# A change to a kernel

A Trainium2 kernel in raw Bass. Each change is traced through the code before it is run; then its result is given, and at the end why.

## The inputs

From the reference program:

~~~python
D_MODEL = 1024
BATCH = 1
SEQ = 512
DEPTH = 1
CTX_LEN = 256
GRID_W = 64
F_GROUPS = 4
F_GROUP_DIM = 128
F_DIM = F_GROUPS * F_GROUP_DIM
NQK_HEADS = 4
NV_HEADS = 8
DK = 128
DV = 128
QK_DIM = NQK_HEADS * DK
V_DIM = NV_HEADS * DV
QKV_DIM = 2 * QK_DIM + V_DIM
CONV_K = 3
CHUNK = 64
BETA_OFF = QKV_DIM
A_OFF = BETA_OFF + 2 * NV_HEADS
GDN_IN_COLS = A_OFF + 2 * NV_HEADS
Z_OFF = GDN_IN_COLS
F_OFF = Z_OFF + V_DIM
GA_OFF = F_OFF + F_DIM
GB_OFF = GA_OFF + D_MODEL
IN_COLS = GB_OFF + D_MODEL
N_EXPERTS = 32
TOP_K = 4
D_EXPERT = D_MODEL
SWIGLU_ALPHA = 1.702
SWIGLU_LIMIT = 7.0
MOE_BLOCK = 128
EPS = 1e-6
DEPTH_2 = 2
HEAD_DIM = 64
NA_HEADS = 4
SW_HEADS = 6
SW_KV_HEADS = 2
AX_HEADS = 6
AX_KV_HEADS = 2
MIX_WIDTH = (NA_HEADS + SW_HEADS + AX_HEADS) * HEAD_DIM
NA_WIN_ROWS = 8
NA_WIN_COLS = 16
SW_RADIUS = 128
BLOCK = 128
T5_BUCKETS = 32
T5_MAX_DIST = 128
ROPE_THETA = 10000.0
FFN_HIDDEN = ((8 * D_MODEL + 3 * 256 - 1) // (3 * 256)) * 256
IN_WIDTH = sum(IN_SPLITS)
def setup_inputs(seed=0):
    out = dict(first_inputs(seed))
    for name, value in second_inputs(seed + 1).items():
        if name != "x":
            out[name + "_2"] = value
    return out
def setup_inputs(seed=0):
    import zlib
    import numpy as np
    out = dict(_drawn_inputs(seed))
    spreads = {}
    factors = {'ctx': 8.0,
     'c_ctx': 8.0,
     'norm1_g': 3.558,
     'gdn_norm_g': 5.773,
     'b_router': 5.091,
     'b_gate': 8.0,
     'b_up': 8.0,
     'b_down': 8.0,
     'g_attn_2': 8.0,
     'rpb_na_2': 7.161,
     'sink_sw_2': 8.0,
     't5_table_2': 8.0,
     'gq_ax_2': 8.0,
     'gk_ax_2': 8.0,
     'g_group_2': 8.0,
     'g_ffn_2': 8.0,
     'g_final_2': 5.451}
    for name, (base, spread) in spreads.items():
        noise = np.random.default_rng([zlib.crc32(name.encode()), seed]).standard_normal(out[name].shape)
        drawn = base * np.exp(spread * noise) if base else spread * noise
        out[name] = __import__('jax').numpy.asarray(drawn.astype(out[name].dtype))
    for name, factor in factors.items():
        out[name] = (out[name] * factor).astype(out[name].dtype)
    return out
~~~

## The kernel

This version passes the check below. Parts that the changes do not touch are left out, as marked.

~~~python
from contextlib import ExitStack
import math
import numpy as np
import concourse.bass as bass
from concourse import mybir
F32 = mybir.dt.float32
F32R = mybir.dt.float32r
I32 = mybir.dt.int32
U32 = mybir.dt.uint32
ACT = mybir.ActivationFunctionType
ALU = mybir.AluOpType
AX = mybir.AxisListType
P = 128
D = 1024
KD = D // P
SEQ = 512
NT = SEQ // P
CTX = 256
NC = CTX // P
GRID_W = 64
# ... lines 21 to 37 left out
HD = 64
NA_H, SW_H, AX_H, KV_H = 4, 6, 6, 2
# ... lines 40 to 47 left out
        self.hi, self.lo = hi, lo
# ... lines 49 to 53 left out
    nc.tensor.matmul(out, lhs.hi, rhs.hi, start=start, stop=False)
    nc.tensor.matmul(out, lhs.hi, rhs.lo, start=False, stop=False)
    return nc.tensor.matmul(out, lhs.lo, rhs.hi, start=False, stop=stop)
# ... lines 57 to 65 left out
class Stage:
    def __init__(self, nc, name, sems, rings=(), pool_dma=()):
        self.nc, self.name, self.sems, self.rings, self.pool_dma = nc, name, sems, rings, pool_dma
    def __enter__(self):
        self.stack = ExitStack()
        self.handles = []
        def sem(label):
            h = self.nc.alloc_semaphore(f"{self.name}_{label}", num=FIRST_SEM + len(self.handles))
            self.handles.append(h)
            return h
        made = {label: sem(label) for label in self.sems}
        for ring, n in self.rings:
            made[ring] = [sem(f"{ring}{i}") for i in range(n)]
        for label, n in self.pool_dma:
            made[label] = [self.nc.alloc_semaphore(f"{self.name}_{label}{i}") for i in range(n)]
            if n == 1:
                made[label] = made[label][0]
        self.s = made
        return self
    def sb(self, name, shape, dtype=F32):
        return place(self.nc, self.stack, f"{self.name}_{name}", shape, dtype)
    def block(self):
        self.blk = self.stack.enter_context(ExitStack())
        return self.blk.enter_context(self.nc.Block())
    def __exit__(self, *exc):
        if exc[0] is not None:
            return False
        self.blk.close()
        self.nc.all_engine_barrier(sems_to_clear=range(FIRST_SEM, FIRST_SEM + len(self.handles)))
        for h in self.handles:
            self.nc.release_semaphore(h)
        self.stack.close()
        return False
def front_stage(nc, g, I, C, uT, uTc, room, begin):
# ... lines 100 to 104 left out
    HALF, TW = KD // 2, 2 * P
# ... lines 106 to 112 left out
        rt = st.sb("rt", [P, NC + NT])
        rs = st.sb("rs", [P, NC + NT])
        junk = st.sb("junk", [P, D])
        WP = pair(st.sb, "WP", [P, RP, HK, BANK])
        flat = room.rearrange("p m t -> p (m t)")
# ... lines 118 to 161 left out
            def turn(r):
                for t in (2 * r, 2 * r + 1):
                    pe.wait_ge(s["xn"], t + 1)
                    for k in range(KD):
                        last = nc.tensor.transpose(column(r)[:, k, (t % 2) * P:(t % 2 + 1) * P], xn[:, t, k::KD], g.ident[:, :])
                last.then_inc(s["tr"], 1)
# ... lines 168 to 213 left out
            def high(r, h):
                act.wait_ge(s["fd" if h else "fa"], r + 1)
                nc.scalar.copy(parts[r][0].hi[half(r, h)], full[:, r % 2, h * HALF:(h + 1) * HALF, :]).then_inc(s["fh"], 1)
# ... lines 217 to 264 left out
                nc.vector.tensor_tensor(WP.lo[:, i % RP], raw[i % RAW], WP.hi[:, i % RP].bitcast(F32), ALU.subtract).then_inc(s["lo"], 1)
# ... lines 266 to 296 left out
        self.base = 0
    def at(self, W):
        self.W = W
# ... lines 300 to 310 left out
        self.sources, self.at, self.mod_at, self.mods = [], [], [], mods
        self.begun, self.pre = 0, 0
        for p, src in enumerate(pieces):
# ... lines 314 to 370 left out
        self.before = [sum(steps[:i]) for i in range(len(steps) + 1)]
# ... lines 372 to 444 left out
        self.rs = st.sb("nrs", [P, NT])
        self.bias = st.sb("nsb", [P, NT])
# ... lines 447 to 462 left out
    def reciprocal(self, dve, t):
        dve.wait_ge(self.s["nrt"], t + 1)
        self.nc.vector.reciprocal(self.rs[:, t:t + 1], self.g.root[:, t:t + 1]).then_inc(self.s["nrs"], 1)
        dve.wait_ge(self.s["nrs"], t + 1)
# ... lines 467 to 470 left out
class TileNorm(TileRoots):
    sems = TileRoots.sems + ["nxn", "ntr", "nfa", "nfd", "nhi", "nlo"]
    HALF = KD // 2
# ... lines 474 to 480 left out
    def low(self, t):
        return slice(None), slice(0, self.HALF), slice(t * P, (t + 1) * P)
    def high(self, t):
        return slice(None), slice(self.HALF, KD), slice(t * P, (t + 1) * P)
    def turn(self, pe, t):
        pe.wait_ge(self.s["nxn"], t + 1)
        if t >= 2:
            pe.wait_ge(self.s["nfa"], t - 1)
            pe.wait_ge(self.s["nfd"], t - 1)
        for n in range(KD):
            k = n // 2 + self.HALF * (n % 2)
            last = self.nc.tensor.transpose(self.column(t, k), self.xn[:, t % 2, k::KD], self.g.ident[:, :])
        last.then_inc(self.s["ntr"], 1)
# ... lines 494 to 520 left out
        for i, (at, part) in enumerate(((self.high(t), full[:, self.HALF:KD, :]), (self.low(t), full[:, 0:self.HALF, :]))):
# ... lines 522 to 546 left out
    def turn(self, pe, t):
        pass
# ... lines 549 to 837 left out
def qkv_stage(nc, g, I, uT, uTc, qkvT, scratch, W, taps):
    NM, R, RP, SL = QKV // P, 2, 3, 3
    NQ, NR = 2 * NQK, 2 * NQK
# ... lines 841 to 844 left out
    HALF = T // 2
# ... lines 846 to 858 left out
        flat = g.x[:, :, :].rearrange("p t d -> p (t d)")
        at = 0
        def part(n, rows=P):
# ... lines 862 to 872 left out
        mk = part(RB, SW_H)
# ... lines 874 to 876 left out
        rt = part(HALF, NR)
# ... lines 878 to 1169 left out
    PAIRS, W2, SIDE, HP = range(4), 2 * P, NV * P, P // 2
# ... lines 1171 to 1316 left out
            def turn(n, b):
                pe.wait_ge(s["L"], 16 * n + (16 if b else 8))
                if n > 1 and b >= 2:
                    pe.wait_ge(s["S"], 16 * (n - 2) + 4 * b + 4)
                if n and want(n - 1) and b >= 2:
                    pe.wait_ge(s["A2"], 4 * (n - 1 - NC) + 2 * (b - 1))
                for j in range(4):
                    last = nc.tensor.transpose(PS4[:, 2 * b + 1, j, :], L(n)[:, b, j, :], g.ident[:, :])
                last.then_inc(s["p0"], 1)
# ... lines 1326 to 1548 left out
def fourier_stage(nc, g, w_in, dft_feat, dft_seq, uT, FT, following, o, rows):
    with Stage(nc, "fft", ["cs", "cl", "rows", "hi", "lo", "mm", "half", "sg", "zero", "fold", "g", "ga", "o", "oh", "sq", "ss", "qe", "sm", "rt", "rc"], [("w", NG)]) as st:
        s = st.s
        W = st.sb("W", [P, NG, KD, P])
# ... lines 1553 to 1560 left out
        rt = st.sb("rt", [P, NT, NV])
        rc = st.sb("rc", [P, NT, NV])
        qe = st.sb("qe", [P, NT, NQK])
        flat = W[:, :, :, :].rearrange("p g k n -> p (g k n)")
# ... lines 1565 to 1625 left out
            def high(gr):
                act.wait_ge(s["o"], gr + 1)
                nc.scalar.copy(FT.hi[:, gr, :].rearrange("p (m e) -> p e m", e=2), g.PS[:, gr, :].rearrange("p (e m) -> p e m", e=2)).then_inc(s["oh"], 1)
# ... lines 1629 to 1663 left out
            def low(gr):
                dve.wait_ge(s["oh"], gr + 1)
                nc.vector.tensor_tensor(FT.lo[:, gr, :].rearrange("p (m e) -> p e m", e=2), g.PS[:, gr, :].rearrange("p (e m) -> p e m", e=2),
                                        FT.hi[:, gr, :].rearrange("p (m e) -> p e m", e=2).bitcast(F32), ALU.subtract)
            for gr in range(NG):
                dve.wait_ge(s["hi"], gr + 1)
                nc.vector.tensor_tensor(WP.lo[:, gr], W[:, gr], WP.hi[:, gr].bitcast(F32), ALU.subtract).then_inc(s["lo"], 1)
# ... lines 1671 to 1692 left out
def first_half(nc, g, I, C, scratch):
    def into(stack):
        return lambda name, shape, dtype=F32: place(nc, stack, name, shape, dtype)
    def halves(v, off=0):
# ... lines 1697 to 1705 left out
    with ExitStack() as big:
        uT = pair(into(big), "uT", [P, KD, SEQ])
        uT.base = nc.sbuf_base - 2 * KD * SEQ * 4
        g.qlen = into(big)("qlen", [P, NT, NQK])
        with ExitStack() as mid:
            sb = into(mid)
            g.cum = sb("cum", [P, 2, P])
            g.cols = sb("cols", [P, 5, NC + NT, 2 * NV])
# ... lines 1714 to 1717 left out
            with ExitStack() as m2:
                uTc = pair(into(m2), "uTc", [P, KD, CTX])
                uTc.base = nc.sbuf_base - 2 * KD * CTX * 4
                W = into(m2)("qkv_W", [P, 2, KD, 2 * P])
# ... lines 1722 to 1730 left out
            g.S = sb("S", [P, 2 * NV, DH])
# ... lines 1732 to 1776 left out
def shape_tables():
    i = np.arange(P)
    ident = np.eye(P, dtype=np.float32)
# ... lines 1780 to 1797 left out
    scale = 1.0 / np.sqrt(SEQ * P)
    even = 2 * np.pi * ((2 * i[:, None] * m[None, :]) % SEQ) / SEQ
    odd = 2 * np.pi * ((i[:, None] * (2 * m[None, :] + 1)) % SEQ) / SEQ
    turns = 1.0 - 2.0 * (m % 2)
# ... lines 1802 to 1805 left out
def common(nc, ctx, I):
    def sb(name, shape, dtype=F32):
        return place(nc, ctx, name, shape, dtype)
    g = Shared()
    g.PS = ctx.enter_context(nc.psum_tensor("PS", [P, 8, BANK], F32))
# ... lines 1811 to 1813 left out
    g.early = ctx.enter_context(nc.semaphore("qkv_begun"))
# ... lines 1815 to 1817 left out
    g.ident = sb("ident", [P, P])
    g.ones = sb("ones", [P, P])
    g.eps = sb("eps", [P, 1])
# ... lines 1821 to 1825 left out
    g.root = sb("root", [P, NT])
# ... lines 1827 to 1850 left out
def router_stage(nc, g, I, r, xrows, gain, shift):
    NS = NT * TOPK
    with Stage(nc, "rt", ["ldw", "ldc", "rs", "xn", "st", "tr", "ha", "hd", "mm", "lgT", "lt", "lg", "v8", "i8", "idf", "nv", "ex", "rc", "oh", "mask",
                          "pos", "nb", "sc", "dst", "pr", "sl", "slu", "int", "pf", "ob", "obt", "op", "tab", "cmp", "eid", "tre"]) as st:
        s = st.s
        rs = st.sb("rs", [P, NT])
# ... lines 1857 to 1878 left out
        base = st.sb("base", [P, NE])
# ... lines 1880 to 1983 left out
            nc.vector.tensor_tensor_scan(end[:, :], g.ones[:, 0:NE], nb[:, :], 0.0, ALU.mult, ALU.add).then_inc(s["sc"], 1)
            dve.wait_ge(s["sc"], 1)
            nc.vector.tensor_tensor(base[:, :], end[:, :], nb[:, :], ALU.subtract).then_inc(s["sc"], 1)
# ... lines 1987 to 2020 left out
def experts_stage(nc, g, I, r, xrows, ybuf, gain, shift):
    RAW, RP, STEP = 6, 4, 12
    with Stage(nc, "ex", ["tx", "xf", "xh", "xT", "gm", "um", "sg", "h", "act", "ta", "ah", "aT", "y", "yst", "icp", "step",
                          "hi", "used", "brow", "bz", "bh", "bl", "sel"], [("w", RAW), ("lo", RP)], [("xg", 1)]) as st:
        s = st.s
        W = st.sb("W", [P, RAW, 2, D])
# ... lines 2027 to 2044 left out
        tr = g.PS[:, 0:2, :].rearrange("p b (k n) -> p (b k) n", n=P)
# ... lines 2046 to 2050 left out
        def _(sp):
# ... lines 2052 to 2057 left out
            def bias(row, b, e):
# ... lines 2059 to 2227 left out
        def _(dve):
# ... lines 2229 to 2231 left out
                nc.vector.tensor_tensor(WP.lo[:, c % RP], W[:, c % RAW], WP.hi[:, c % RP].bitcast(F32), ALU.subtract).then_inc(s["lo"][c % RP], 1)
            def bias_lo(n):
                dve.wait_ge(s["bh"], n)
                low = slice(LO_ROW, LO_ROW + 2)
# ... lines 2236 to 2291 left out
def combine_stage(nc, g, I, r, ybuf, gate, gain, shift, dst, begin, ahead):
    N, R, HALF = NT * TOPK, (NT - 1) * TOPK, KD // 2
    PK = (TOPK - 1,) * (NT - 1) + (TOPK - 2,)
    before = [sum(PK[:t]) for t in range(NT)]
    HI2, LO2 = slice(NE, 2 * NE), slice(2 * NE, 3 * NE)
    with Stage(nc, "cb", ["ldb", "ldg", "wp", "wf", "w3", "wt", "wfh", "wfl", "bh", "bl", "dg", "acc", "row", "m", "v", "yg", "sq1", "rt1", "rs1", "sq2", "q2", "rt2", "rs2",
# ... lines 2298 to 2307 left out
        dg = st.sb("dg", [P, sum(PK), P])
        y = st.sb("y", [P, NT, D])
        ss = st.sb("ss", [P, 2, NT])
        rt = st.sb("rt", [P, 2, NT])
        rs = st.sb("rs", [P, 2, NT])
# ... lines 2313 to 2342 left out
        def _(pe):
            def bias(t):
                for h in range(2):
                    nc.tensor.matmul(sums(t)[:, h, :], wft[:, t * P:(t + 1) * P], bd3[:, h * BANK:(h + 1) * BANK], start=True, stop=False)
            def turn(t):
                pe.wait_ge(s["xn"], t + 1)
                for k in range(KD):
                    last = nc.tensor.transpose(column(t, k), xn[:, t % 2, k::KD], g.ident[:, :])
                last.then_inc(s["tr"], 1)
# ... lines 2352 to 2371 left out
        def _(act):
# ... lines 2373 to 2376 left out
            def high(t, h):
                nc.scalar.copy(dst.hi[half(t, h)], full[:, t % 2, h * HALF:(h + 1) * HALF, :]).then_inc(s["hi"], 1)
# ... lines 2379 to 2415 left out
                    nc.vector.tensor_scalar(dg[:, before[t] + k, :], g.ident[:, :], r.wk[:, t, k:k + 1], None, ALU.mult).then_inc(s["dg"], 1)
# ... lines 2417 to 2430 left out
                    nc.vector.tensor_tensor(dst.lo[half(t, h)], full[:, t % 2, h * HALF:(h + 1) * HALF, :], dst.hi[half(t, h)].bitcast(F32), ALU.subtract).then_inc(s["lo"], 1)
# ... lines 2432 to 2477 left out
    def sb(name, shape, dtype=F32):
        return place(nc, right, name, shape, dtype, side="right")
# ... lines 2480 to 2490 left out
SW_OFF = 3 * NA_H * HD
AX_OFF = SW_OFF + (SW_H + 2 * KV_H) * HD
SCALE = HD ** -0.5
RB = 512
NA_WIN_R, NA_WIN_C = 8, 16
NDR = 2 * NA_WIN_R - 2
class AxialNorm(Side):
    sems = ["xsq", "xss", "xrt", "xrc", "xn", "xgn", "xr", "xo"]
    FIRST = 10
    NH = AX_H + KV_H
    def __init__(self, nc, g, pj, vv):
        self.nc, self.g, self.vv = nc, g, vv
# ... lines 2503 to 2508 left out
        self.rt = st.sb("xrt", [P, NT, NH])
# ... lines 2510 to 2528 left out
    def dve(self, dve, p):
# ... lines 2530 to 2534 left out
        if p == self.FIRST + 1:
            dve.wait_ge(s["xrt"], 1)
            nc.vector.reciprocal(self.rc[:, :, :], self.rt[:, :, :]).then_inc(s["xrc"], 1)
# ... lines 2538 to 2540 left out
    def tile(self, dve, t):
        nc, s, x, tmp, gg, NH = self.nc, self.s, self.x, self.tmp, self.gg, self.NH
        nc.vector.tensor_tensor(x[:, t], x[:, t], self.rc[:, t, :, None].to_broadcast([P, NH, HD]), ALU.mult).then_inc(s["xn"], 1)
        dve.wait_ge(s["xn"], t + 1)
        nc.vector.tensor_tensor(x[:, t, 0:AX_H], x[:, t, 0:AX_H], gg[:, 0:1, :].to_broadcast([P, AX_H, HD]), ALU.mult).then_inc(s["xgn"], 1)
        nc.vector.tensor_tensor(x[:, t, AX_H:], x[:, t, AX_H:], gg[:, 1:2, :].to_broadcast([P, KV_H, HD]), ALU.mult).then_inc(s["xgn"], 1)
# ... lines 2547 to 2560 left out
        nc.vector.tensor_tensor(x1, tmp[:, 0], tmp[:, 1], ALU.subtract).then_inc(s["xo"], 1)
        nc.vector.tensor_tensor(x2, tmp[:, 2], tmp[:, 3], ALU.add).then_inc(s["xo"], 1)
def load_tables(nc, g, sp, rep_dram, sw_dram):
    L = 2 * NA_WIN_R - 1
    for h in range(NA_H):
        for rl in range(2):
            src = bass.AP(rep_dram.tensor, (h * L + 1 - rl) * P + GRID_W - 1, [[NA_H * L * P - 1, GRID_W], [P, NDR], [1, GRID_W]])
            sp.dma_start(g.natab[rl * GRID_W:(rl + 1) * GRID_W, h], src).then_inc(g.tables, 16)
    sp.dma_start(g.swtab[:, :, :], bass.AP(sw_dram.tensor, P - 1, [[SW_H * RB - 1, P], [RB, SW_H], [1, 3 * P]])).then_inc(g.tables, 16)
TABLE_LOADS = 2 * NA_H + 1
HEADS = NA_H + SW_H + AX_H
KEYS = NA_H + 2 * KV_H
PAIRS = HEADS // 2
GROUPS = ((0, NA_H // 2, NA_H * HD), (NA_H // 2, (NA_H + SW_H) // 2, SW_H * HD), ((NA_H + SW_H) // 2, PAIRS, AX_H * HD))
# ... lines 2575 to 2586 left out
def key_of(hh):
    if hh < NA_H:
        return hh
    if hh < NA_H + SW_H:
        return NA_H + (hh - NA_H) // 3
    return NA_H + KV_H + (hh - NA_H - SW_H) // 3
VALUES = 1024
def value_at(i):
    if i < NA_H:
        return (0, 128, 192, 320)[i]
    return 448 + 320 * ((i - NA_H) // KV_H) + 128 * ((i - NA_H) % KV_H)
def attention_stage(nc, g, name, pj, qs, ks, vv, landed, mk, sk, small, gg, hT, following, first):
# ... lines 2599 to 2610 stand in the diff
                       pj[:, :, VN:VN + NA_H * HD].rearrange("p t (a b d) -> p t a b d", b=2, d=HD)[:, :, :, j, :]))
    for j, off in enumerate((VS, VA)):
        vparts.append((lambda v, j=j: v[:, :, 448 + 320 * j:704 + 320 * j].rearrange("p t (a x) -> p t a x", x=2 * HD)[:, :, :, 0:HD],
                       pj[:, :, off:off + KV_H * HD].rearrange("p t (a d) -> p t a d", d=HD)))
    def keys(n):
        hh, t = divmod(n, NT)
# ... lines 2617 to 2619 left out
    def is_sw(n):
        return NA_H <= n // NT < NA_H + SW_H
# ... lines 2622 to 2627 left out
    def column_step(n, after):
        for j0, j1, width in GROUPS[:2]:
            at = n - (8 * j1 + 8) - after
            if at >= 0 and at % 2 == 0 and at // 2 < j1 - j0:
# ... lines 2632 to 2646 stand in the diff
            k0, k1 = keys(n)
            return sc[:, n % 4, AT:AT + (k1 - k0) * P]
        def columns(j):
            return room.ycol[:, j, :]
        def squares(j):
            return room.ysq[:, j % 2, :]
        @blk.sync
        def _(sp):
            sp.wait_ge(g.tables, landed)
            sp.wait_ge(s["bs"], (NA_H + SW_H) * NT)
# ... lines 2657 to 2675 stand in the diff
                    pool.wait_ge(s["ex"], n - 3)
                    nc.gpsimd.tensor_copy(sc[:, n % 4, AT - 1:AT], nk[:, h:h + 1]).then_inc(s["sk"], 1)
# ... lines 2678 to 2683 stand in the diff
                        at = (slice(None), a, 2 - a, slice(a * P, (a + 1) * P))
                        nc.gpsimd.memset(pT.hi[at].bitcast(F32), 0.0)
                        nc.gpsimd.memset(pT.lo[at].bitcast(F32), 0.0).then_inc(s["zf"], 1)
            pool.wait_ge(s["hd"], 2 * NA_H + 2)
# ... lines 2688 to 2700 stand in the diff
                    pe.wait_ge(s["dg"], q + 1)
                    nc.tensor.matmul(g.PS[:, 7, :], g.ones[:, :], rs, start=True, stop=True).then_inc(s["bc"], 1)
                m = n + 1
                if m < N:
                    hh, t = divmod(m, NT)
# ... lines 2706 to 2720 stand in the diff
                        last = nc.tensor.transpose(g.PS[:, 3 + m % 2, k * P:(k + 1) * P], sc[:, m % 4, AT + k * P:AT + (k + 1) * P], g.ident[:, :])
                    last.then_inc(s["tr"], 1)
                hf, late = divmod(n - 6, 2)
                if 0 <= hf < 2 * HEADS:
                    hh, a = divmod(hf, 2)
                    j, b = divmod(hh, 2)
                    sw = NA_H <= hh < NA_H + SW_H
# ... lines 2728 to 2733 stand in the diff
                        if b == 0 and a == 0 and j >= 2:
                            pe.wait_ge(s["y"], 2 * (j - 1))
                        if hh == NA_H:
                            pe.wait_ge(s["zf"], a + 1)
                    at = value_at(key_of(hh)) - HD * b
                    for k in over[2 * late:2 * late + 2]:
                        last = matmul3(nc, g.PS[:, 5 + j % 2, 2 * P * a:2 * P * (a + 1)], Pair(vv.hi[:, k, at:at + P], vv.lo[:, k, at:at + P]),
                                       pT[:, a, k, :], b == 0 and a == 0 and k == 0, b == 1 and a == 1 and k == NT - 1)
                    if late:
                        last.then_inc(s["hd"], 1)
                j, at = divmod(n - 16, 8)
# ... lines 2745 to 2750 stand in the diff
                        last = nc.tensor.matmul(g.PS[:, 7, :], g.ones[:, :], squares(j), start=j == GROUPS[q][0], stop=j == GROUPS[q][1] - 1)
                    else:
                        for t in range(NT):
                            last = nc.tensor.matmul(g.PS[:, 7, t:t + 1], squares(j)[:, t * P:(t + 1) * P], g.ones[:, 0:1],
                                                    start=t == 0 and j == GROUPS[q][0], stop=t == NT - 1 and j == GROUPS[q][1] - 1)
# ... lines 2756 to 2770 stand in the diff
                    hh, t = divmod(m, NT)
                    k0, k1 = keys(m)
                    act.wait_ge(s["tr"], m + 1)
                    if m % 2 == 0 and m >= 4:
# ... lines 2775 to 2780 stand in the diff
                    at = sc[:, n % 4, AT - 1 if is_sw(n) else AT:AT + (k1 - k0) * P]
                    if is_sw(n):
                        act.wait_ge(s["sk"], n - NA_H * NT + 1)
                    nc.scalar.activation(at, at, ACT.Exp, scale=-1.0, bias=mn[:, n:n + 1], accum_out=den[:, n:n + 1]).then_inc(s["ex"], 1)
                j, at = divmod(n - 14, 8)
                if at == 0 and 0 <= j < PAIRS:
                    act.wait_ge(s["hd"], 4 * j + 4)
                    if j >= 2:
                        act.wait_ge(s["ss"], j - 1)
                    nc.scalar.mul(columns(j), g.PS[:, 5 + j % 2, :], gg[:, j:j + 1]).then_inc(s["y"], 1)
                    nc.scalar.activation(squares(j), g.PS[:, 5 + j % 2, :], ACT.Square).then_inc(s["y"], 1)
                q = group_step(n, 1)
                if q is not None:
                    act.wait_ge(s["ss"], GROUPS[q][1])
                    if q:
                        act.wait_ge(s["dg"], q)
                    nc.scalar.activation(room.root, g.PS[:, 7, 0:NT], ACT.Sqrt, bias=g.eps[:, 0:1], scale=1.0 / GROUPS[q][2]).then_inc(s["rt"], 1)
                k = column_step(n, 4)
                if k is not None:
                    act.wait_ge(s["fu"], k + 1)
                    nc.scalar.copy(hT.hi[:, k, :], columns(k)).then_inc(s["hh"], 1)
        @blk.vector
# ... lines 2803 to 2818 stand in the diff
                    k0, k1 = keys(n)
                    w = (k1 - k0) * P
                    if hh < NA_H:
# ... lines 2822 to 2829 stand in the diff
                        start = nk[:, hh - NA_H:hh - NA_H + 1]
                    else:
# ... lines 2832 to 2849 stand in the diff
                    nc.vector.reciprocal(rd[:, m:m + 1], den[:, m:m + 1]).then_inc(s["rd"], 1)
                m = n - 4
                if 0 <= m < N:
                    hh, t = divmod(m, NT)
                    k0, k1 = keys(m)
                    at = (slice(None), t // 2, slice(k0, k1), slice((t % 2) * P, (t % 2 + 1) * P))
                    dve.wait_ge(s["ph"], m + 1)
                    view = g.PS[:, 3 + m % 2, 0:(k1 - k0) * P].rearrange("p (k c) -> p k c", c=P)
                    nc.vector.tensor_tensor(pT.lo[at], view, pT.hi[at].bitcast(F32), ALU.subtract).then_inc(s["pl"], 1)
                q = group_step(n, 2)
                if q is not None:
                    dve.wait_ge(s["rt"], q + 1)
                    nc.vector.reciprocal(room.root, room.root).then_inc(s["rs"], 1)
                    dve.wait_ge(s["rs"], q + 1)
                    if q:
                        dve.wait_ge(s["bc"], q)
                    nc.vector.tensor_tensor(rs.rearrange("p (t n) -> p t n", n=P), g.ident[:, None, :].to_broadcast([P, NT, P]),
                                            room.root[:, :, None].to_broadcast([P, NT, P]), ALU.mult).then_inc(s["dg"], 1)
                k = column_step(n, 3)
                if k is not None:
                    dve.wait_ge(s["bc"], 1 + (k >= GROUPS[1][0]))
                    dve.wait_ge(s["y"], 2 * k + 1)
                    nc.vector.tensor_tensor(columns(k), columns(k), g.PS[:, 7, :], ALU.mult).then_inc(s["fu"], 1)
                k = column_step(n, 5)
                if k is not None:
                    dve.wait_ge(s["hh"], k + 1)
                    nc.vector.tensor_tensor(hT.lo[:, k, :], columns(k), hT.hi[:, k, :].bitcast(F32), ALU.subtract)
class LateGroup(Side):
    sems = ["lrt", "lrs", "lfu", "lhh", "llo"]
    def __init__(self, nc, g, pj, hT):
        self.nc, self.g, self.hT = nc, g, hT
        self.room = LateGroup.room(pj)
        self.cols = range(GROUPS[2][0], GROUPS[2][1])
    @staticmethod
# ... lines 2884 to 2895 stand in the diff
    def tiles(self, st):
        self.s = st.s
    def pe(self, pe, p):
        if p in (1, 2):
            pe.wait_ge(self.s["llo"], len(self.cols) if p == 2 else 1)
    def act(self, act, p):
        nc, g, s = self.nc, self.g, self.s
        if p == 0:
            nc.scalar.activation(self.room.rs, g.PS[:, 7, :], ACT.Sqrt, bias=g.eps[:, 0:1], scale=1.0 / GROUPS[2][2]).then_inc(s["lrt"], 1)
        if p == 3:
            for i, k in enumerate(self.cols):
                act.wait_ge(s["lfu"], i + 1)
                nc.scalar.copy(self.hT.hi[:, k, :], self.room.ycol[:, k, :]).then_inc(s["lhh"], 1)
    def dve(self, dve, p):
        nc, s, room = self.nc, self.s, self.room
        if p == 1:
            dve.wait_ge(s["lrt"], 1)
            nc.vector.reciprocal(room.rs, room.rs).then_inc(s["lrs"], 1)
            dve.wait_ge(s["lrs"], 1)
            for k in self.cols:
                nc.vector.tensor_tensor(room.ycol[:, k, :], room.ycol[:, k, :], room.rs, ALU.mult).then_inc(s["lfu"], 1)
        if p == 2:
            for i, k in enumerate(self.cols):
                dve.wait_ge(s["lhh"], i + 1)
                nc.vector.tensor_tensor(self.hT.lo[:, k, :], room.ycol[:, k, :], self.hT.hi[:, k, :].bitcast(F32), ALU.subtract).then_inc(s["llo"], 1)
def ffn_up_pieces(w_gu):
    gv = w_gu.rearrange("(p k) (u n) -> p k u n", k=KD, u=2)
    return [gv[:, :, u, m * P:(m + 1) * P] for m in range(MF) for u in range(2)]
def one_by_one(p):
    u, at = divmod(p, 6)
    return min(7 * KD, KD * u + min(KD, 2 * at + 2))
def ffn_up_stage(nc, g, name, hT, ha, stream, following, acc, first):
# ... lines 2928 to 2930 left out
    with Stage(nc, name, ["hi", "done", "gu", "sl", "ha", "hh", "hl"] + (mods.sems if mods else [])) as st:
# ... lines 2932 to 2959 left out
        def _(act):
            for m in range(MF + 1):
# ... lines 2962 to 2969 left out
                if m:
# ... lines 2971 to 2975 left out
                    nc.scalar.copy(ha.hi[:, m - 1, :], sl[:, :]).then_inc(s["hh"], 1)
        @blk.vector
        def _(dve):
            for m in range(MF + 1):
                if m < MF:
                    for p in (2 * m, 2 * m + 1):
                        n = stream.at[p]
                        if p >= pre:
                            w = split(p)
                            dve.wait_ge(s["hi"], p + 1 - pre)
                            nc.vector.tensor_tensor(w.lo, ring.slot(n, stream.sources[n]), w.hi.bitcast(F32), ALU.subtract).then_inc(s["done"], 1)
# ... lines 2987 to 3003 left out
    st = Shared()
    rest = ModUnits(nc, g, [(g.mods[1], u) for u in (3, 4)]) if l == 0 else None
    wi = columns(I["w_in_2"][l].rearrange("(p k) n -> p k n", k=KD), IN2)
    st.pj = Stream(linear_pieces([wi[c] for c in PJ_ORDER], KD), rest, lambda p: min(2 * KD, -(-2 * KD * p // 13)))
    st.wo = Stream(linear_pieces(columns(I["w_o_2"][l].rearrange("(k p) n -> p k n", p=P), D), KD))
    st.fu = Stream(ffn_up_pieces(I["w_gu_2"][l]), ModUnits(nc, g, [(g.mods[1], 5)] + [(following, u) for u in range(6)]) if following else None, one_by_one)
    st.fd = Stream(linear_pieces(columns(I["w_down_2"][l].rearrange("(m p) n -> p m n", p=P), D), MF))
    return st
def layer(nc, g, I, l, scratch, streams, r, right, firsts, hT, out, first):
# ... lines 3013 to 3018 left out
    def at(name):
        return I[name][l:l + 1]
    def vec(name):
        return I[name][l]
    with ExitStack() as ctx:
        def sb(name, shape, stack=ctx):
            return place(nc, stack, named(name), shape)
# ... lines 3026 to 3029 left out
        with ExitStack() as att:
            def part(name, shape, dtype):
# ... lines 3032 to 3034 left out
            mk = sb("lmk", [P, GRID_W], att)
            small = (sb("lnk", [P, SW_H], att), sb("lzero", [P, 1], att))
            pj = sb("lpj", [P, NT, IN2], att)
            vv = pair(part, named("lvv"), [P, NT, VALUES])
            g.behind = nc.sbuf_base
            if l:
                firsts.enter_context(nc.sbuf_tensor(named("lpf_room"), [P, 2, 2, BANK], F32))
# ... lines 3042 to 3051 left out
            flat = g.ring.W[:, :, :].rearrange("p s n -> p (s n)")
# ... lines 3053 to 3060 left out
            with nc.sbuf_tensor(named("lqs"), [P, HEADS, SEQ], F32R) as qs:
                attention_stage(nc, g, named("at"), pj, qs, hT, vv, 16 * TABLE_LOADS * (l + 1), mk, sk, small, gg, hT, mine.wo, first)
            flat = pj[:, :, :].rearrange("p t n -> p (t n)")
# ... lines 3064 to 3069 left out
        base = nc.sbuf_base - 2 * MF * SEQ * 4
# ... lines 3071 to 3085 left out
def second_block(nc, g, I, scratch, out, r, right, firsts):
    with ExitStack() as ctx:
        g.ring.at(place(nc, ctx, "ringb", [P, RING, PIECE]))
        streams = [layer_streams(nc, g, I, l) for l in range(LAYERS)]
        hT = pair(lambda n, shape, dtype: place(nc, ctx, n, shape, dtype), "lhT", [P, KD, SEQ])
# ... lines 3091 to 3118 left out
def build_program(nc, I, out):
    def dram(name, shape, dtype=F32):
        return nc.dram_tensor(name, shape, dtype, kind="Internal").ap()
# ... lines 3122 to 3130 left out
    with ExitStack() as ctx:
        g = common(nc, ctx, I)
        C = g.gates[:, 0:NC, :]
# ... lines 3134 to 3153 left out
    I = {k[3:]: nc.dram_tensor(k, v.shape, _mybir.dt.from_np(v.dtype), kind="ExternalInput").ap() for k, v in arrays.items()}
# ... lines 3155 to 3158 left out
~~~

## The check

Each version is built for the chip and then run in the instruction-level simulator with its race detector on. The run must end, and the outputs must be finite and agree with the reference within bounds. A version can fail by a data race, a semaphore race, a deadlock, NaN or inf, wrong values, a read of memory that it has not written, or a refusal by the build. The simulator fills memory that was never written with NaN and refuses most reads of bytes that still belong to an earlier tile.

## Change 1, to the kernel above

~~~diff
--- before.py
+++ after.py
@@ -2599,12 +2599,17 @@
     N = HEADS * NT
     SLOT, AT = SEQ + 4, 4
     VN, VS, VA = 2 * NA_H * HD, SW_OFF + (SW_H + KV_H) * HD, AX_OFF + (AX_H + KV_H) * HD
-    DUP = 6
     cols = []
     for i in range(KEYS):
         cols.append(("k", i))
         cols += [("q", hh) for hh in range(HEADS) if key_of(hh) == i]
-    C = len(cols)
+    C, FIRST = len(cols), 2 * NA_H
+    bank = list(range(FIRST)) + [5, 6, 7, 3, 4, 5, 6, 7] + [6, 7] * 4
+    turned = {}
+    for c in range(FIRST, C):
+        turned.setdefault(-1 if c == FIRST else c - FIRST - 2, []).append(c)
+    before = [max([p for p in range(c) if bank[p] == bank[c]], default=None) for c in range(C)]
+    last_in = {b: max(c for c in range(C) if bank[c] == b) for b in range(8)}
     vparts = []
     for j in range(2):
         vparts.append((lambda v, j=j: v[:, :, 0:384].rearrange("p t (a x) -> p t a x", x=192)[:, :, :, 2 * HD * j:2 * HD * j + HD],
@@ -2632,15 +2637,19 @@
                 return j0 + at // 2
         return None
     LAST = 8 * PAIRS + 9
-    with Stage(nc, name, ["two", "ct", "ch", "cl", "vh", "vl", "vd", "neg", "mk", "mp", "ah",
+    qs_base = nc.sbuf_base - HEADS * SEQ * 4
+    with Stage(nc, name, ["two", "ct", "ch", "cl", "vh", "vl", "vd", "neg", "mk", "ah",
                           "sk", "zf", "sc", "bs", "ex", "rd", "na", "tr", "ph", "pl", "hd", "pv", "y", "ss", "rt", "rs", "dg", "bc", "fu", "hh"]) as st:
         s = st.s
-        base = nc.sbuf_base
         pT = pair(st.sb, "pT", [P, 2, NT, 2 * P])
-        twice = nc.alloc_sbuf_tensor_at(name + "_twice", [P, DUP, NT, 2, HD], F32, offset=base)
+        early = nc.alloc_sbuf_tensor_at(name + "_early", [P, FIRST, NT, 2 * HD], F32, offset=nc.sbuf_base - 4 * NT * 2 * P * 4)
         room = LateGroup.room(pj)
         sc, rs = room.sc, room.rs
-        den, rd, mn = room.den, room.rd, room.mn
+        den, rd, mn = st.sb("den", [P, N]), st.sb("rd", [P, N]), st.sb("mn", [P, N])
+        turns = [st.sb("turn", [P, NT, 2 * HD])[:, :, :], room.spare,
+                 nc.alloc_sbuf_tensor_at(name + "_third", [P, NT, 2 * HD], F32, offset=qs_base + (HEADS - 1) * SEQ * 4)[:, :, :]]
+        def twice(c):
+            return early[:, c] if c < FIRST else turns[(c - FIRST) % 3]
         nk, zero = small
         blk = st.block()
         def score(n):
@@ -2657,19 +2666,27 @@
             following.begin(sp, g.ring)
         @blk.gpsimd
         def _(pool):
-            for c, (kind, i) in enumerate(cols):
-                if c >= DUP:
-                    pool.wait_ge(s["ct"], c - DUP + 1)
+            def double(c):
+                kind, i = cols[c]
                 off = key_at(i) if kind == "k" else query_at(i)
-                nc.gpsimd.tensor_copy(twice[:, c % DUP], pj[:, :, None, off:off + HD].to_broadcast([P, NT, 2, HD])).then_inc(s["two"], 1)
+                if c >= FIRST + 3:
+                    pool.wait_ge(s["ct"], c - 2)
+                nc.gpsimd.tensor_copy(twice(c).rearrange("p t (b d) -> p t b d", b=2),
+                                      pj[:, :, None, off:off + HD].to_broadcast([P, NT, 2, HD])).then_inc(s["two"], 1)
+            def masked(h):
+                return nc.gpsimd.tensor_tensor(g.natab[:, h], g.natab[:, h], mk[:, None, :].to_broadcast([P, NDR, GRID_W]), ALU.add)
+            for c in range(FIRST):
+                double(c)
             pool.wait_ge(g.tables, landed)
-            nc.gpsimd.tensor_tensor(g.natab[:, 0], g.natab[:, 0], mk[:, None, :].to_broadcast([P, NDR, GRID_W]), ALU.add).then_inc(s["mk"], 1)
+            pool.wait_ge(s["vd"], 2)
+            masked(0).then_inc(s["mk"], 1)
+            for c in range(FIRST, FIRST + 3):
+                double(c)
+            masked(1).then_inc(s["mk"], 1)
             for n in (2, 3):
                 at, src = vparts[n]
                 pool.wait_ge(s["vh"], n + 1)
                 nc.gpsimd.tensor_tensor(at(vv.lo), src, at(vv.hi).bitcast(F32), ALU.subtract).then_inc(s["vl"], 1)
-            for h in range(1, NA_H):
-                nc.gpsimd.tensor_tensor(g.natab[:, h], g.natab[:, h], mk[:, None, :].to_broadcast([P, NDR, GRID_W]), ALU.add).then_inc(s["mp"], 1)
             for n in range(LAST):
                 if n < N and is_sw(n):
                     h = n // NT - NA_H
@@ -2678,6 +2695,11 @@
                 if 0 < n <= N:
                     pool.wait_ge(s["rd"], n)
                     nc.gpsimd.tensor_scalar(score(n - 1), score(n - 1), rd[:, n - 1:n], None, ALU.mult).then_inc(s["na"], 1)
+                for c in turned.get(n + 1, []):
+                    if c >= FIRST + 3:
+                        double(c)
+                if n in (3, 6):
+                    masked(n // 3 + 1).then_inc(s["mk"], 1)
                 for a in range(2):
                     if n == (NA_H + 1) * NT + 2 * a:
                         pool.wait_ge(s["hd"], 2 * NA_H - 1 + a)
@@ -2688,13 +2710,15 @@
             first.split(pool, g.ring, following, 0, s["ah"])
         @blk.tensor
         def _(pe):
-            for c, (kind, i) in enumerate(cols):
+            def turn(c):
                 pe.wait_ge(s["two"], c + 1)
-                if c >= 8:
-                    pe.wait_ge(s["cl"], c - 7)
+                if before[c] is not None:
+                    pe.wait_ge(s["cl"], before[c] + 1)
                 for t in range(NT):
-                    last = nc.tensor.transpose(g.PS[:, c % 8, t * P:(t + 1) * P], twice[:, c % DUP, t].rearrange("p b d -> p (b d)"), g.ident[:, :])
+                    last = nc.tensor.transpose(g.PS[:, bank[c], t * P:(t + 1) * P], twice(c)[:, t], g.ident[:, :])
                 last.then_inc(s["ct"], 1)
+            for c in range(FIRST):
+                turn(c)
             for n in range(-1, LAST):
                 q = group_step(n, 3)
                 if q is not None:
@@ -2706,15 +2730,21 @@
                     k0, k1 = keys(m)
                     if m >= 3:
                         pe.wait_ge(s["bs"], m - 2)
-                    else:
-                        pe.wait_ge(s["cl"], C - 8 + m + 1)
+                    elif m == 0:
+                        pe.wait_ge(s["cl"], FIRST)
+                    if m == FIRST // 2 * NT:
+                        pe.wait_ge(s["cl"], C)
                     out, q, i = g.PS[:, m % 3, 0:(k1 - k0) * P], qs[:, hh, t * P:(t + 1) * P], key_of(hh)
                     nc.tensor.matmul(out, q, ks.hi[:, i, k0 * P:k1 * P], start=True, stop=False)
                     nc.tensor.matmul(out, q, ks.lo[:, i, k0 * P:k1 * P], start=False, stop=True).then_inc(s["sc"], 1)
+                for c in turned.get(n, []):
+                    turn(c)
                 m = n - 3
                 if 0 <= m < N:
                     k0, k1 = keys(m)
                     pe.wait_ge(s["na"], m + 1)
+                    if m < 2:
+                        pe.wait_ge(s["cl"], last_in[3 + m] + 1)
                     if m >= 2:
                         pe.wait_ge(s["pl"], m - 1)
                     for k in range(k1 - k0):
@@ -2728,6 +2758,8 @@
                     over = range(a, a + 3) if sw else range(NT)
                     if not late:
                         pe.wait_ge(s["pl"], 2 * (hf + 1))
+                        if b == 0 and a == 0 and j < 2:
+                            pe.wait_ge(s["cl"], last_in[5 + j] + 1)
                         if hf == 0:
                             pe.wait_ge(s["vl"], 2)
                             pe.wait_ge(s["vd"], 2)
@@ -2745,6 +2777,8 @@
                 if at == 0 and 0 <= j < PAIRS:
                     q = [i for i in range(3) if GROUPS[i][0] <= j < GROUPS[i][1]][0]
                     pe.wait_ge(s["y"], 2 * j + 2)
+                    if j == 0:
+                        pe.wait_ge(s["cl"], last_in[7] + 1)
                     if q and j == GROUPS[q][0]:
                         pe.wait_ge(s["fu"], j)
                     if q == 2:
@@ -2756,15 +2790,19 @@
                     last.then_inc(s["ss"], 1)
         @blk.scalar
         def _(act):
-            for c, (kind, i) in enumerate(cols):
+            def high(c):
+                kind, i = cols[c]
                 act.wait_ge(s["ct"], c + 1)
                 if kind == "k":
-                    nc.scalar.copy(ks.hi[:, i, :], g.PS[:, c % 8, :]).then_inc(s["ch"], 1)
+                    nc.scalar.copy(ks.hi[:, i, :], g.PS[:, bank[c], :]).then_inc(s["ch"], 1)
                 else:
-                    nc.scalar.mul(qs[:, i, :], g.PS[:, c % 8, :], SCALE).then_inc(s["ch"], 1)
-                if c == 7:
-                    for at, src in vparts:
-                        nc.scalar.copy(at(vv.hi), src).then_inc(s["vh"], 1)
+                    nc.scalar.mul(qs[:, i, :], g.PS[:, bank[c], :], SCALE).then_inc(s["ch"], 1)
+            for at, src in vparts[0:2]:
+                nc.scalar.copy(at(vv.hi), src).then_inc(s["vh"], 1)
+            for c in range(FIRST):
+                high(c)
+            for at, src in vparts[2:4]:
+                nc.scalar.copy(at(vv.hi), src).then_inc(s["vh"], 1)
             for n in range(LAST):
                 m = n - 4
                 if 0 <= m < N:
@@ -2775,6 +2813,8 @@
                         act.wait_ge(s["hd"], m // 2 - 1)
                     view = g.PS[:, 3 + m % 2, 0:(k1 - k0) * P].rearrange("p (k c) -> p k c", c=P)
                     nc.scalar.copy(pT.hi[:, t // 2, k0:k1, (t % 2) * P:(t % 2 + 1) * P], view).then_inc(s["ph"], 1)
+                for c in turned.get(n - 1, []):
+                    high(c)
                 if n < N:
                     k0, k1 = keys(n)
                     act.wait_ge(s["bs"], n + 1)
@@ -2803,16 +2843,23 @@
         def _(dve):
             nc.vector.tensor_scalar(nk[:, :], sk[:, :], -1.0, None, ALU.mult).then_inc(s["neg"], 1)
             nc.vector.memset(zero[:, :], 0.0).then_inc(s["neg"], 1)
-            for c, (kind, i) in enumerate(cols):
+            def low(c):
+                kind, i = cols[c]
                 dve.wait_ge(s["ch"], c + 1)
                 if kind == "k":
-                    nc.vector.tensor_tensor(ks.lo[:, i, :], g.PS[:, c % 8, :], ks.hi[:, i, :].bitcast(F32), ALU.subtract).then_inc(s["cl"], 1)
+                    nc.vector.tensor_tensor(ks.lo[:, i, :], g.PS[:, bank[c], :], ks.hi[:, i, :].bitcast(F32), ALU.subtract).then_inc(s["cl"], 1)
                 else:
-                    low = qs[HD:P, i, :]
-                    nc.vector.scalar_tensor_tensor(out=low, in0=g.PS[HD:P, c % 8, :], scalar=SCALE, in1=low.bitcast(F32),
+                    part = qs[HD:P, i, :]
+                    nc.vector.scalar_tensor_tensor(out=part, in0=g.PS[HD:P, bank[c], :], scalar=SCALE, in1=part.bitcast(F32),
                                                    op0=ALU.mult, op1=ALU.subtract).then_inc(s["cl"], 1)
+            for n in range(2):
+                at, src = vparts[n]
+                dve.wait_ge(s["vh"], n + 1)
+                nc.vector.tensor_tensor(at(vv.lo), src, at(vv.hi).bitcast(F32), ALU.subtract).then_inc(s["vd"], 1)
+            for c in range(FIRST):
+                low(c)
             dve.wait_ge(s["neg"], 2)
-            dve.wait_ge(s["mk"], 1)
+            dve.wait_ge(s["vd"], 2)
             for n in range(LAST):
                 if n < N:
                     hh, t = divmod(n, NT)
@@ -2822,8 +2869,8 @@
                         i0 = NA_WIN_R - 2 - 2 * t
                         bias = g.natab[:, hh, i0:i0 + ROWS, :].rearrange("p i c -> p (i c)")
                         start = -NEG
-                        if t == 0 and hh:
-                            dve.wait_ge(s["mp"], hh)
+                        if t == 0:
+                            dve.wait_ge(s["mk"], hh + 1)
                     elif is_sw(n):
                         o = (k0 - (t - 1)) * P
                         bias = g.swtab[:, hh - NA_H, o:o + w]
@@ -2832,18 +2879,12 @@
                         bias = zero[:, 0:1].to_broadcast([P, w])
                         start = -NEG
                     dve.wait_ge(s["sc"], n + 1)
-                    if n in (0, 2):
-                        dve.wait_ge(s["vl"], n // 2 + 1)
-                    if n == 3:
-                        dve.wait_ge(s["vd"], 2)
                     if n >= 4:
                         dve.wait_ge(s["tr"], n - 3)
                     nc.vector.tensor_tensor_reduce(out=score(n), in0=g.PS[:, n % 3, 0:w], in1=bias, scale=-1.0, scalar=start,
                                                    op0=ALU.add, op1=ALU.min, accum_out=mn[:, n:n + 1]).then_inc(s["bs"], 1)
-                if n in (1, 2):
-                    at, src = vparts[n - 1]
-                    dve.wait_ge(s["vh"], n)
-                    nc.vector.tensor_tensor(at(vv.lo), src, at(vv.hi).bitcast(F32), ALU.subtract).then_inc(s["vd"], 1)
+                for c in turned.get(n - 1, []):
+                    low(c)
                 m = n - 1
                 if 0 <= m < N:
                     dve.wait_ge(s["ex"], m + 1)
@@ -2884,12 +2925,12 @@
     def room(pj):
         N, SLOT = HEADS * NT, SEQ + 4
         flat = pj[:, :, :].rearrange("p t n -> p (t n)")
-        at = SW_OFF + 4 * SLOT
+        at = SW_OFF + SEQ + NT
         r = Shared()
-        r.den, r.rd, r.mn = (flat[:, i * N:(i + 1) * N] for i in range(3))
-        r.rs = flat[:, 3 * N:3 * N + SEQ]
-        r.root = flat[:, 3 * N + SEQ:3 * N + SEQ + NT]
-        r.sc = flat[:, SW_OFF:at].rearrange("p (s n) -> p s n", n=SLOT)
+        r.sc = pj[:, :, 0:SLOT]
+        r.spare = pj[:, :, SLOT:SLOT + 2 * HD]
+        r.rs = flat[:, SW_OFF:SW_OFF + SEQ]
+        r.root = flat[:, SW_OFF + SEQ:at]
         r.ycol = flat[:, at:at + PAIRS * SEQ].rearrange("p (j n) -> p j n", n=SEQ)
         r.ysq = flat[:, at + PAIRS * SEQ:at + (PAIRS + 2) * SEQ].rearrange("p (j n) -> p j n", n=SEQ)
         return r
~~~

### Trace

1. Hunks in order.
- Setup: `DUP` goes. `FIRST = 8`, `C = 24`, and `bank`, `turned`, `before`, `last_in` map columns to PSUM banks and trips.
- Stage head: semaphore `mp` goes. `early` aliases pT; `den`, `rd`, `mn` become stage tiles; three turn buffers are made (tile `turn`, `room.spare`, the last head of qs).
- Pool: eight doubles first, then the mask of head 0, doubles 8 to 10 and the mask of head 1. The other doubles and masks sit inside the n loop.
- PE, ACT, DVE: `turn`, `high` and `low` for c >= 8 go into the loop, with new `cl` waits. NA value splits move before the loop. The `vl`/`vd` waits in DVE's loop go.
- `LateGroup.room`: `sc = pj[:, :, 0:SLOT]`, `spare` beside it, `rs` and `root` at SW_OFF, and `at = SW_OFF + SEQ + NT`. `ycol` and `ysq` are flat from `at`.

2. Lists. `cols` is k0,q0,..,k3,q3 (8), then k4,q4,q5,q6, k5,q7..q9, k6,q10..q12, k7,q13..q15, so C = 24. `bank` has 8+8+8 = 24 entries. `turned` gives -1:[8,9], 0:[10], 1:[11], up to 13:[23]. Lengths agree.

3. Does `early` fit its alias? pT is two parts of 2·4·256·4 = 8192 B, 16384 B in all. `early` is 8·4·128·4 = 16384 B, from `nc.sbuf_base - 16384`. ACT first writes pT at n = 4, behind `tr`. PE's score 0 waited `cl` >= 8, so all eight transposes have read `early`. Closed by `pe.wait_ge(s["cl"], FIRST)`.

4. Turn buffers. Column c reuses the buffer of c-3, and Pool waits `ct` >= c-2, which is the transpose of c-3. The third buffer, head 15 of qs, serves c = 10,13,16,19,22. Head 15 is written by `high(23)` after `ct` >= 24, so c = 22 has been read. `spare` is columns 516..643 of each pj row, inside NA's values (512..767). Its first writer is double(9), after `pool.wait_ge(s["vd"], 2)`; each `vd` follows DVE's read and, through `vh`, ACT's. Closed.

5. Can the loop stall? Trip 1: PE turn(11) waits `two` >= 12, which Pool reaches at n = 0 with `ct` >= 9, given at PE n = -1. Trip 2: turn(12) waits `two` >= 13; Pool n = 1 needs `rd` 1, from DVE n = 1, which needs `sc` 2 from PE n = 0. Middle trip: c = 17 at PE n = 7 waits `cl` >= 16, and low(15) is in DVE n = 6. Last: c = 23 at PE n = 13, high and low at n = 14; PE n = 15 handles m = 16 and waits `cl` >= 24. Of PE's counts, DVE n = 14 waits directly only on `sc` 15 (PE n = 13) and `tr` 11. No cycle.

6. Banks against later users. Bank 3: c = 11, and the transpose m = 0 at n = 3 waits `cl` >= 12. Bank 4: c = 12, and m = 1 waits 13. Bank 5: c = 13, and hf = 0 at n = 6 waits 14. Bank 6: c = 22, and hf = 4 at n = 14 waits 23, given by DVE n = 13. Bank 7: c = 23, and j = 0 at n = 16 waits 24. All close. The Trainium skill's page on PSUM asks for a guard by bank × quadrant; `ct`, `ch`, `cl` chain the three engines on each bank.

7. Masks. DVE waits `mk` >= hh+1 at t = 0. Head 2 (n = 8) is masked in Pool's n = 3 and head 3 (n = 12) in Pool's n = 6. Closed.

8. Where do the new room views lie in pj? From the constants, SW_OFF = 768, AX_OFF = 768 + 10·64 = 1408, and VA = 1408 + 8·64 = 1920 with 128 value columns after it, so a row is 2048 columns if the layout ends there. IN2's own line is left out. The old room ended at 768 + 2064 + 10·512 = 7952, inside 4·2048 = 8192, which agrees. With rows of 2048, the new `sc` slots start at flat 0, 2048, 4096 and 6144, each 516 long. `rs` is 768..1279 and `root` 1280..1283. `at` = 1284.

9. Does `ycol` miss those slots? `ycol` is 1284..5379. Pair 0 is 1284..1795, pair 1 is 1796..2307, and `ysq` is 5380..6403. Pair 1 covers 2048..2307, the first 260 words of score slot 1. `ysq` slot 1 is 5892..6403 and covers 6144..6403, the start of score slot 3. Later pairs also cover slots 1 and 2 and the spare of row 1. Avoiding all of this would need rows wider than 6400 words, over 100 KB for pj; the column offsets give no sign of that.

10. First trips. At n = 14 ACT writes `columns(0)`, 1284..1795 in row 0: SW values and AX queries. Their doubles ended by `ct` 24, which high(23) waited for in that same ACT trip. SW values are read for `vh` 3 by ACT and for `vl` by Pool before its loop, and the `two` counts of later columns follow them. `squares(0)`, 5380..5891, is row 2 beyond its slot. Pair 0 is harmless.

11. Pair 1, at n = 22 (`divmod(22 - 14, 8)` = (1, 0)). ACT waits `act.wait_ge(s["hd"], 4 * j + 4)`, that is 8, and runs `nc.scalar.mul(columns(j), ...)`, writing 1796..2307. Slot 1 then holds score 21. After its Exp, score 21 still goes through Pool's `tensor_scalar(score(n - 1), ...)` in Pool trip 22, and through PE's transposes of m = 21 at n = 24. Do ACT's waits order those? `bs` >= 23 needs DVE trip 22's score, with `sc` 23 and `tr` 19. `hd` >= 8 comes from hf = 7, late, at PE n = 21, where `na` has been waited only to 19. Nothing awaits `na` 22 or `tr` 22. Is the slot's live range really hit? Score 21 is SW head 5 - NA_H = 1, t = 1, so keys 0..2 and 384 words from AT = 4: flat 2052..2435, overlapping 2052..2307.

12. The write to `squares(1)` at n = 22 likewise meets slot 3: DVE writes score 23 there after `sc` 24 and `tr` 20, with no wait on `y`. ACT has waited only `bs` 23, so these two writes also lack an order.

13. In the old layout `ycol` started at 2832, just past the four slots packed from 768 to 2831. The move to strided slots takes that separation away, and no new semaphore replaces it.

14. Weighing. Aliases, banks, masks and the interleaved counts close. The room views collide: ACT's write of `columns(1)` is unordered with Pool's in-place multiply of score 21, and `squares(1)` with DVE's score 23. Overwritten scores would also give wrong values, but the conflicting accesses have no ordering on any schedule, so the race detector should report first. The one dependence on a hidden line is IN2 = 2048, which the offsets support. The forecast is a data race on pj's bytes around n = 22 of the attention loop.

Verdict before the run: it fails with a data race (chance of passing: 5 in 100).

### Result

The version failed with a data race.

~~~text
RaceCondition: Single-core race (core 0)
WRITE(lpj0) without proper synchronization with prior op WRITE(lpj0) which is Pool instruction #414, but this WRITE is only synchronized with Pool instructions through #413.
Prior Instruction I-11861 :  PL TensorScalarPtr wait:S[at0_rd]>=22 out=[dt.float32@lpj0_set+2052:[[8192, 128], [1, 384]]] in=[dt.float32@lpj0_set+2052:[[8192, 128], [1, 384]], dt.float32@at0_rd_set+21:[[64, 128], [1, 1]]] op0=AluOpType.mult reverse0=False op1=AluOpType.bypass reverse1=False apply_transpose=False is_tensor_scalar_addr=False is_scalar_tensor_tensor=False is_tensor_tensor_scan=False negate_second_output=False  update:S[at0_na]++1
Current Instruction I-13252 : ACT Activation wait:S[at0_hd]>=8 out=[dt.float32@lpj0_set+1796:[[8192, 128], [1, 512]]] in=[dt.float32@PS_set+3072:[[4096, 128], [1, 512]], 0, dt.float32@lgg0_set+1:[[8, 128], [1, 1]], 0] func=ActivationFunctionType.Identity  update:S[at0_y]++1
~~~

## Trying a fix

Step 11 found this fault. The ACT write `lpj0+1796`, 512 words, is `columns(1)`, waiting only `at0_hd` 8; Pool #414 multiplies score 21 at 2052, 384 words. Strided `sc` needs disjoint column blocks, which also cures step 12's `squares(1)` collision.

~~~diff
--- before.py
+++ after.py
@@ -2657,5 +2657,5 @@
             return sc[:, n % 4, AT:AT + (k1 - k0) * P]
         def columns(j):
-            return room.ycol[:, j, :]
+            return room.ycol[j]
         def squares(j):
             return room.ysq[:, j % 2, :]
@@ -2926,12 +2926,12 @@
         N, SLOT = HEADS * NT, SEQ + 4
         flat = pj[:, :, :].rearrange("p t n -> p (t n)")
-        at = SW_OFF + SEQ + NT
+        a, b = SW_OFF, SW_OFF + SEQ
         r = Shared()
         r.sc = pj[:, :, 0:SLOT]
         r.spare = pj[:, :, SLOT:SLOT + 2 * HD]
         r.rs = flat[:, SW_OFF:SW_OFF + SEQ]
-        r.root = flat[:, SW_OFF + SEQ:at]
-        r.ycol = flat[:, at:at + PAIRS * SEQ].rearrange("p (j n) -> p j n", n=SEQ)
-        r.ysq = flat[:, at + PAIRS * SEQ:at + (PAIRS + 2) * SEQ].rearrange("p (j n) -> p j n", n=SEQ)
+        r.root = flat[:, b + SEQ:b + SEQ + NT]
+        r.ycol = [pj[:, t, o:o + SEQ] for t, o in ((2, a), (2, b), (1, a), (3, a), (3, b), (2, a), (2, b), (3, 0))]
+        r.ysq = pj[:, 0:2, b:b + SEQ]
         return r
     def tiles(self, st):
@@ -2947,5 +2947,5 @@
             for i, k in enumerate(self.cols):
                 act.wait_ge(s["lfu"], i + 1)
-                nc.scalar.copy(self.hT.hi[:, k, :], self.room.ycol[:, k, :]).then_inc(s["lhh"], 1)
+                nc.scalar.copy(self.hT.hi[:, k, :], self.room.ycol[k]).then_inc(s["lhh"], 1)
     def dve(self, dve, p):
         nc, s, room = self.nc, self.s, self.room
@@ -2955,9 +2955,9 @@
             dve.wait_ge(s["lrs"], 1)
             for k in self.cols:
-                nc.vector.tensor_tensor(room.ycol[:, k, :], room.ycol[:, k, :], room.rs, ALU.mult).then_inc(s["lfu"], 1)
+                nc.vector.tensor_tensor(room.ycol[k], room.ycol[k], room.rs, ALU.mult).then_inc(s["lfu"], 1)
         if p == 2:
             for i, k in enumerate(self.cols):
                 dve.wait_ge(s["lhh"], i + 1)
-                nc.vector.tensor_tensor(self.hT.lo[:, k, :], room.ycol[:, k, :], self.hT.hi[:, k, :].bitcast(F32), ALU.subtract).then_inc(s["llo"], 1)
+                nc.vector.tensor_tensor(self.hT.lo[:, k, :], room.ycol[k], self.hT.hi[:, k, :].bitcast(F32), ALU.subtract).then_inc(s["llo"], 1)
 def ffn_up_pieces(w_gu):
     gv = w_gu.rearrange("(p k) (u n) -> p k u n", k=KD, u=2)
~~~

Score slots keep words 0 to 515 of each row; the blocks occupy 768 to 1791 and `root` 1792 to 1795. Pairs 5 and 6 reuse blocks dead since trips 29 and 31, ordered by `bs`. Pair 7 takes slot 3 after `hd` 32, past the last transpose. The main risk is the left-out lines after attention, which may claim parts of `pj` that the late columns now occupy. Chance of passing: 77 in 100.

The patched version passed the check.

The run confirms the patch; the patched version was not run on a chip. It cures the fault and adds no wait, so the change stays whole. `at0_hd` 8 is the wait on the ACT write itself; ACT's trip 22 has also passed `bs` 23 and `sk` 7, neither of which covers the multiply. The blocks are not all disjoint: pair 7 shares slot 3's words. The `ysq` move was not tested alone.

## Why change 1 failed

Where two engines touch the same bytes and at least one of them writes, waits must order the two accesses. Before the change no such wait was needed: the kernel packed its slots in 768 to 2831 and began `ycol` at 2832. A chip would meet the fault too: engines are independent, says the Trainium skill's architecture page. Moreover DVE's score 25 overwrites pair 1's bytes before `column_step` uses them at n = 29 (not run).

The trace in hindsight. The forecast was right, with the right cause. Steps 8 to 11 decided it. Step 11 leaves out ACT's `sk` wait of 7, which covers Pool's small copy for n = 22 and so explains where the message's order stops, but its claim stands.

Step 10 is false in one detail: "1284..1795 in row 0: SW values and AX queries". AX queries end at 1791, so 1792 to 1795 are AX key words. Its conclusion holds, since `ct` 24 covers those doubles too.

Step 8 rested on the hidden width IN2, and step 11 on the hidden body of `keys`. So step 14 is false where it calls IN2 "the one dependence on a hidden line". The message settles both, with its row of 8192 words and its 384.

Step 12's second fault, `squares(1)` on score 23, recounts correctly (no run showed it). The patched version lacks it: `squares(1)` is row 1, columns 1280 to 1791, outside every score slot.

To carry over. When the layout of scratch views in one buffer changes, write out the flat range of every view cut from that buffer. For each overlap that involves a write, check that the waits of the engines order the accesses and that no bytes are overwritten before their last use.
